# A change to a kernel

A Trainium2 kernel in raw Bass. Each change is traced through the code before it is run; then its result is given, and at the end why.

## The inputs

From the reference program:

~~~python
D_MODEL = 1024
BATCH = 1
SEQ = 256
DEPTH = 2
N_MIXERS = 2
N_META = 16
D_FF = 2816
CONV_WIDTH = 3
HEAD_DIM = 64
V_DIM = 2 * HEAD_DIM
N_HEADS = D_MODEL // (2 * HEAD_DIM)
ROT_DIM = HEAD_DIM // 4
ROPE_THETA = 500000.0
Q_BLOCK = 128
FRONT_PAD = Q_BLOCK - N_META
N_CONV_LAYERS = (DEPTH + N_MIXERS - 1) // N_MIXERS
N_ATTN_LAYERS = DEPTH // N_MIXERS
NORM_EPS = 1e-6
SUBLN_EPS = 1e-5
NEG_INF = -1e30
DEPTH_2 = 1
HEAD_DIM_2 = 128
DSA_HEADS = 4
MOBA_HEADS = 4
IDX_HEADS = 8
IDX_DIM = 64
DSA_TOPK_MAX = 256
MOBA_BLOCK = 256
MOBA_TOPK = 3
D_FF_2 = -(-8 * D_MODEL // 768) * 256
ROPE_THETA_2 = 10000.0
EPS = 1e-6
NEG = -1e30
DSA_Q_BLOCK = 128
MOBA_Q_BLOCK = 32
DSA_W = DSA_HEADS * HEAD_DIM_2
MOBA_W = MOBA_HEADS * HEAD_DIM_2
IN_SIZES = (DSA_W, DSA_W, DSA_W, IDX_HEADS * IDX_DIM, IDX_DIM, IDX_HEADS,
            MOBA_W, MOBA_W, MOBA_W, D_MODEL, D_MODEL)
IN_W = sum(IN_SIZES)
N_MOD = 6
_drawn_inputs = setup_inputs
def setup_inputs(seed=0):
    out = dict(first_inputs(seed))
    for name, value in second_inputs(seed + 1).items():
        if name != "x":
            out[name + "_2"] = value
    return out
def setup_inputs(seed=0):
    import zlib
    import numpy as np
    out = dict(_drawn_inputs(seed))
    spreads = {}
    factors = {'attn_subln_g': 4.648,
     'ln_ffn2': 3.121,
     'b_mod_2': 3.16,
     'g_mix_norm_2': 8.0,
     'g_ffn_norm_2': 6.875,
     'g_q_dsa_2': 8.0,
     'g_k_dsa_2': 8.0,
     'g_q_moba_2': 8.0,
     'g_k_moba_2': 8.0}
    for name, (base, spread) in spreads.items():
        noise = np.random.default_rng([zlib.crc32(name.encode()), seed]).standard_normal(out[name].shape)
        drawn = base * np.exp(spread * noise) if base else spread * noise
        out[name] = __import__('jax').numpy.asarray(drawn.astype(out[name].dtype))
    for name, factor in factors.items():
        out[name] = (out[name] * factor).astype(out[name].dtype)
    return out
~~~

## The kernel

This version passes the check below. Parts that the changes do not touch are left out, as marked.

~~~python
import math
from contextlib import ExitStack
import numpy as np
import concourse.bass as bass
from concourse import mybir
F32, F32R, BF16 = mybir.dt.float32, mybir.dt.float32r, mybir.dt.bfloat16
ACT = mybir.ActivationFunctionType
ALU = mybir.AluOpType
AX = mybir.AxisListType
P = 128
D = 1024
KT = D // P
SEQ, META = 256, 16
TOK = SEQ + META
# ... lines 15 to 18 left out
GROUP = 4
# ... lines 20 to 48 left out
class Stage:
    def __init__(self, plan, name, units, tiles, tokens, k_outer, quad_banks=False, tail=False):
        self.name, self.units, self.tiles, self.T = name, units, tiles, tokens
        self.cols = SEQ + 2 if name == "gate_up" and plan["u"] > N_SHIFTED else tokens
        self.u0, self.t0 = plan["u"], plan["t"]
# ... lines 54 to 66 left out
        for n in range(units):
# ... lines 68 to 80 left out
            if last:
                done += 8 if k_outer else GROUP
# ... lines 83 to 86 left out
    def evicted(self, t):
        return t - self.e_shift
    def tile(self, g):
        if self.name != "w_in":
            return self.t0 + GROUP * g
        return self.t0 + GROUP * (g + 1 if g == 0 else g + 1 - ROW_GROUPS)
    def bank(self, t):
        first = 2 * GROUP if self.name == "w_in" else GROUP
        return (t - self.t0) % 4 if self.quad and t >= self.t0 + first else (t + self.shift) % 8
def build(nc, w_units, mod_units, x_in, vectors, constants, tables2, out):
    ctx = ExitStack()
    with ctx:
# ... lines 99 to 107 left out
        for layer in range(2):
# ... lines 109 to 115 left out
            else:
                stage("qkv", "qkv", 12, 24, TOK, False, True)
# ... lines 118 to 121 left out
        plan["shift"] = GROUP
# ... lines 123 to 131 left out
        for key, n_silu, n_event, n_tiles, x in (
                (("up", 0), 11, 11, FT, 8), ("conv_in", 0, 4, 8, 8), (("up", 1), 11, 11, FT, 8),
                (("up", 2), 11, 11, FT, 8), ("qkv", 0, 4, 8, 8), (("up", 3), 11, 11, FT, 8),
# ... lines 135 to 155 left out
        qk1 = at("qk1", free1 + 4 * TOK * 4, [P, 2, 4, TOK])
# ... lines 157 to 160 left out
        KB = 1024
# ... lines 162 to 168 left out
        gates = at("gates", 32 * KB, [P, 16, SEQ])
# ... lines 170 to 226 left out
        ps = ctx.enter_context(nc.psum_tensor("ps", [P, 8, 512], F32))
# ... lines 228 to 233 left out
        S = {n: sem(n) for n in (
            "hi_ready", "lo_ready", "hi_piece", "lo_piece", "eps_ready", "lam_product", "warm_ready", "warmed", "weights_used", "tile_done", "tile_evicted",
# ... lines 236 to 254 left out
        QK_GROUP, V_GROUP = (0, 2, 3, 5), (1, 4)
        ROW_BANKS = ((0, 1), (2, 3))
# ... lines 257 to 302 left out
        def _(gp):
# ... lines 304 to 307 left out
            for u in range(MOD_UNITS):
# ... lines 309 to 312 left out
                if u == 3 * MOD_PER:
                    gp.wait_ge(S["x_ready"], X0["qkv"] + 1)
# ... lines 315 to 324 left out
        def _(pe):
            c = Count()
            def three_pass(dst, slot, col, hi, lo, start, stop):
                wh, wl = w_hi[:, slot, col:col + P], w_lo[:, slot, col:col + P]
                pe.matmul(dst, wh, hi, start=start, stop=False)
                pe.matmul(dst, wh, lo, start=False, stop=False)
                return pe.matmul(dst, wl, hi, start=False, stop=stop)
            def hi_passes(dst, slot, col, hi):
                pe.matmul(dst, w_hi[:, slot, col:col + P], hi, start=True, stop=False)
                pe.matmul(dst, w_lo[:, slot, col:col + P], hi, start=False, stop=False)
            def wait_bank(st, t, shift=0):
                n = st.evicted(t - (3 if st.quad else 7))
                if t < st.t0 + 8:
                    if st.after_tail:
                        return
                    if st.first_fresh:
                        n = st.evicted(st.t0)
                elif st.name == "w_in" and t < st.t0 + 3 * GROUP:
                    m = t - st.t0 - 2 * GROUP
                    rows_free(ROW_GROUPS - 2 + m // 2, m % 2)
                    return
                pe.wait_ge(S["tile_evicted"], n + shift)
# ... lines 347 to 355 left out
            def group(st, g, xs, i=0, x_base=None, bank_busy=None, between=None, halves=(0, 1)):
                for half in halves:
# ... lines 358 to 361 left out
                    for kk in range(4):
                        k = 4 * half + kk
                        hi_first = x_base is not None and k == 0 and st.u0 > 0
                        if hi_first:
                            pe.wait_ge(S["x_hi_ready"], x_base + 1)
                            for m in range(GROUP):
# ... lines 368 to 378 left out
                        if hi_first:
                            for m in range(GROUP):
# ... lines 381 to 383 left out
                        for m in range(0 if not hi_first else GROUP, GROUP):
# ... lines 385 to 389 left out
                            ins = three_pass(ps[:, st.bank(t), 0:st.cols], u % RING, (kk * GROUP + m) * P,
# ... lines 391 to 398 left out
            def paired(st, g, xs, bank_busy=None, between=None, halves=(0, 1)):
                for half in halves:
                    u = st.u0 + 2 * g + half + (1 if st.name == "w_in" else 0)
                    pe.wait_ge(S["lo_ready"], u + 1)
                    for n in range(8):
                        kk, pair = n % 4, n // 4
                        k = 4 * half + kk
                        for m in (2 * pair, 2 * pair + 1):
# ... lines 407 to 411 left out
                            ins = three_pass(ps[:, st.bank(t), 0:st.cols], u % RING, (kk * GROUP + m) * P,
# ... lines 413 to 515 left out
            def second_group(st, part, jobs=None):
# ... lines 517 to 519 left out
                for n in range(8):
                    k, pair = n % 4, n // 4
                    for m in (2 * pair, 2 * pair + 1):
                        t = st.t0 + GROUP + m
# ... lines 524 to 526 left out
                        ins = three_pass(ps[:, st.bank(t), 0:st.cols], u % RING, (k * GROUP + m) * P,
# ... lines 528 to 535 left out
                        for job in jobs.get(n // 2, ()):
                            job()
                ins.then_inc(S["weights_used"], 1)
                (paired if st.quad else group)(st, 1, (x_hi, x_lo), between=jobs, halves=(1,))
            def first_groups(st, x_base, part=None):
                group_0(st, x_base, part)
                second_group(st, part)
            def gate_up(n, x_base, part=None):
                st = stages["up", n]
                first_groups(st, x_base, part)
                with pe.Fori(0, 4) as i:
                    group(st, 2, (x_hi, x_lo), i)
                    group(st, 3, (x_hi, x_lo), i)
                group(st, 10, (x_hi, x_lo))
            pe.wait_ge(S["warm_ready"], 1)
            for n in range(WARM):
                ins = pe.matmul(ps[:, 0, 0:TOK], ident_b[:, :], mask[:, :], start=True, stop=True)
            ins.then_inc(S["warmed"], 1)
            gate_up(0, 0)
            k_outer(stages["down", 0], (a_hi, a_lo), A0["up", 0])
            conv = stages["conv_in"]
            stats(stages["down", 0], conv)
            first_groups(conv, X0["conv_in"], 0)
            with pe.Fori(0, 2) as i:
                group(conv, 2, (x_hi, x_lo), i)
                group(conv, 3, (x_hi, x_lo), i)
            k_outer(stages["conv_out"], (a_hi, a_lo), A0["conv_in"])
            stats(stages["conv_out"], stages["up", 1])
            gate_up(1, X0["up", 1])
            k_outer(stages["down", 1], (a_hi, a_lo), A0["up", 1])
            stats(stages["down", 1], stages["up", 2])
            gate_up(2, X0["up", 2], 1)
            k_outer(stages["down", 2], (a_hi, a_lo), A0["up", 2])
            qkv = stages["qkv"]
            stats(stages["down", 2], qkv)
            def bank7_free():
                for name, n in (("v_stored", c.now("turned")), ("rotation_read", c.now("rotated")),
                                ("head_std", c.now("head_sums")), ("act_in_ready", I0["qkv"] + c.now("head_spread"))):
                    if n:
                        pe.wait_ge(S[name], n)
            def turn(g, w):
                at_token = (0, META, META + P)[w]
                bank7_free()
                pe.wait_ge(S["tile_evicted"], qkv.evicted(qkv.t0 + GROUP * (V_GROUP[g] + 1)))
                for m in range(4):
                    ins = pe.transpose(ps[:, 7, m * P:(m + 1) * P], v1_T[:, m, at_token:at_token + P], ident)
                ins.then_inc(S["turned"], 1)
                c.up("turned")
            def rot(g, m, bank=7):
                if g == 0 and m == 0:
                    pe.wait_ge(rope1_loaded, 32)
                if bank == 7:
# ... lines 588 to 594 stand in the diff
                g, j, qt = s // 4, s // 2 % 2, s % 2
                n = META + P * (qt + 1)
                pe.wait_ge(S["qk_ready"], 4 * g + 2 + 2 * j)
                if s:
                    pe.wait_ge(S["probs_ready"], 2 * s)
                at_q = META + P * qt
                for comp in range(2):
                    rows = slice(64 * comp, 64 * comp + 64)
                    pe.matmul(ps[:, 4 + comp, 0:n], qk1[rows, g % 2, j, at_q:at_q + P],
                              qk1[rows, g % 2, 2 + j, 0:n], start=True, stop=False)
                for comp in range(2):
                    ins = pe.matmul(ps[:, 4 + comp, n - P:n], ident_b[:, :], mask[:, TOK - P:TOK], start=False, stop=True)
                ins.then_inc(S["scored"], 1)
                c.up("scored")
            def turn_p(s):
                pe.wait_ge(S["weights_ready"], c.up("weights_ready"))
                if s:
                    pe.wait_ge(S["head_sq"], s)
                for w, at_key in enumerate((0, META, META + P)[:s % 2 + 2]):
                    ins = pe.transpose(ps[:, 6, w * P:(w + 1) * P], pair_b[:, 0, at_key:at_key + P], ident)
                ins.then_inc(S["p_turned"], 1)
                c.up("p_turned")
            def values(s):
                pe.wait_ge(S["pT_ready"], s + 1)
                n = s % 2 + 2
                pe.wait_ge(S["v_stored"], 3 * (s // 8) + n)
                for w in range(n):
                    ins = pe.matmul(ps[:, 6, 3 * P:4 * P], v1[:, w, s // 2, :], pT1[:, w, :],
                                    start=w == 0, stop=w == n - 1)
                ins.then_inc(S["pv_done"], 1)
                c.up("pv_done")
            def head_sums(squares, bank, columns=range(8), last=7):
                for n in columns:
                    ins = pe.matmul(ps[:, bank, n:n + 1], squares[:, n // 2, (n % 2) * P:(n % 2) * P + P], ones[:, 0:1],
                                    start=True, stop=True)
                if columns[-1] == last:
                    ins.then_inc(S["head_sums"], 1)
                    c.up("head_sums")
            def head_spread(heads, banks):
                pe.wait_ge(S["head_columns"], c.now("head_sums"))
                for h, bank in zip(heads, (b for b in banks for _ in range(2))):
                    for half in range(2):
                        n = 2 * h + half
                        ins = pe.matmul(ps[:, bank, (n % 4) * P:(n % 4) * P + P],
                                        head_col[:, 8 + n:9 + n].broadcast_to([P, P]), ident, start=True, stop=True)
                ins.then_inc(S["head_spread"], 1)
                c.up("head_spread")
            def subln_sums(half, columns=range(8), last=7):
                bank7_free()
                pe.wait_ge(S["head_sq"], 8 * half + columns[-1] + 1)
                c.n["head_sq"] = 8 * half + columns[-1] + 1
                head_sums(f, 7, columns, last)
# ... lines 647 to 651 left out
            group_0(qkv, X0["qkv"], 2)
            second_group(qkv, 2, {
                1: [lambda: rot(0, 0)], 2: [lambda: rot(0, 2)], 3: [lambda: rot(0, 1)], 4: [lambda: rot(0, 3)],
                7: [lambda: scores(0)]})
            paired(qkv, 2, xs, between={
# ... lines 657 to 662 left out
            paired(qkv, 3, xs, between={
# ... lines 664 to 667 left out
            paired(qkv, 4, xs, between={
# ... lines 669 to 674 left out
            paired(qkv, 5, xs, between={
# ... lines 676 to 687 left out
            def early_slab(k):
                pe.wait_ge(S["tile_evicted"], attn_out.evicted(attn_out.t0))
                slab(attn_out, a_in, A0["qkv"], k // 2, k % 2, early)
            def late_tile(i):
# ... lines 692 to 698 left out
                else:
                    pe.wait_ge(S["act_in_ready"], I0["qkv"] + 4)
# ... lines 701 to 706 left out
            def last_unit():
                u = attn_out.u0 + 3
                pe.wait_ge(S["lo_ready"], u + 1)
                for m in range(8):
                    for k in (6, 7):
                        if m == 0:
                            pe.wait_ge(S["a_ready"], A0["qkv"] + k + 1)
# ... lines 714 to 776 left out
            def key_and_weights():
                pe.wait_ge(S["tile_evicted"], w_in.evicted(w_in.t0 + GROUP))
# ... lines 779 to 788 left out
            def rotate_qi(r):
                pe.wait_ge(S["tile_evicted"], w_in.evicted(w_in.t0 + GROUP * 2))
# ... lines 791 to 803 left out
            def turn_tab(n):
                bank7_free()
                pe.wait_ge(S["tab_scaled"], n + 1)
                for comp in range(2):
                    for qt in range(2):
                        at_col = (2 * comp + qt) * P
                        ins = pe.transpose(ps[:, 7, at_col:at_col + P], gates[:, 2 * n + comp, qt * P:(qt + 1) * P], ident)
# ... lines 811 to 819 left out
            def rows(j, between):
                for half in range(2):
# ... lines 822 to 826 left out
                    for n, (kk, qt) in enumerate(order):
                        k = 4 * half + kk
                        wh, wl = (w[:, u % RING, 4 * P * kk:4 * P * (kk + 1)] for w in (w_hi, w_lo))
                        if k == 0 and j == 0:
                            pe.wait_ge(S["tile_evicted"], w_in.evicted(w_in.t0 + GROUP))
# ... lines 832 to 837 left out
                        dst = ps[:, ROW_BANKS[j % 2][qt], :]
                        xh, xl = (x[:, k, qt * P:(qt + 1) * P] for x in (x_hi, x_lo))
                        pe.matmul(dst, xh, wh, start=k == 0, stop=False)
                        pe.matmul(dst, xl, wh, start=False, stop=False)
                        ins = pe.matmul(dst, xh, wl, start=False, stop=k == KT - 1)
# ... lines 843 to 849 left out
            def first_gates(between):
                u = w_in.u0 + 15
                pe.wait_ge(S["lo_ready"], u + 1)
                for n in range(8):
                    k, pair = n % 4, n // 4
                    for m in (2 * pair, 2 * pair + 1):
# ... lines 856 to 858 left out
                        ins = three_pass(ps[:, w_in.bank(t), 0:SEQ], u % RING, (k * GROUP + m) * P,
# ... lines 860 to 864 left out
            def scores2(s):
                which, pair, qt = s // 4, s // 2 % 2, s % 2
# ... lines 867 to 874 left out
                for comp in range(2):
                    head = 2 * pair + comp
# ... lines 877 to 892 left out
            def values2(s):
                which, pair, n = s // 4, s // 2 % 2, s % 2 + 1
# ... lines 895 to 898 left out
                for comp in range(2):
                    for kt in range(n):
                        ins = pe.matmul(ps[:, 7, comp * P:comp * P + P], v[:, kt, 2 * pair + comp, :],
# ... lines 902 to 939 left out
        def _(dve):
# ... lines 941 to 950 left out
            def split_to(u_end):
                while nxt[0] < min(u_end, n_units):
                    if quarters[0]:
                        low_piece(4 - quarters[0])
                    else:
                        low_part(nxt[0])
                        nxt[0] += 1
# ... lines 958 to 968 left out
            def low_half():
                low_piece(2 if quarters[0] % 2 == 0 else 1)
            def bcast(row, T, n=2):
                return row[:, 0:T].unsqueeze(1).broadcast_to([P, n, T])
            def gated_eviction(n, g, i=0):
                st = stages["up", n]
                T, t, e = st.T, st.t0 + GROUP * g, E0["up", n] + g
# ... lines 976 to 981 left out
                dve.tensor_tensor(gate, ps[:, b:b + 2, 0:C], bcast(rstd, C), ALU.mult).then_inc(S["tile_evicted"], 2)
                dve.wait_ge(S["tile_done"], t + 4 + 8 * i)
                dve.tensor_tensor(up, ps[:, b + 2:b + 4, 0:C], bcast(rstd, C), ALU.mult).then_inc(S["tile_evicted"], 2)
                dve.wait_ge(S["tile_evicted"], st.evicted(t + 4) + 8 * i)
# ... lines 986 to 998 left out
            def gate_up(n):
                st = stages["up", n]
                for g in range(2):
                    split_to(st.u0 + 2 * g + 5)
                    gated_eviction(n, g)
                split_to(st.u0 + 9)
# ... lines 1005 to 1039 left out
            def down(n, mod_work=iter(())):
                st = stages["down", n]
                for n, u in enumerate(range(nxt[0], end_of(st) + 1)):
                    if n in (0, 1, 3, 4, 6, 7):
                        next(mod_work, None)
                    split_to(u + 1)
# ... lines 1046 to 1068 left out
            def tail(st, gain, nx, next_gain, shift=None, normed=True):
                T = st.T
                off = TOK - T
                split_to(nx.u0 + (1 if st is stages["attn_out"] else 2))
# ... lines 1073 to 1090 left out
            def update_and_prepare(T, off, gain, next_gain, shift, normed, nx, update=True, spread=None, src=None, between=None):
# ... lines 1092 to 1096 left out
                for m in range(8 + 2):
# ... lines 1098 to 1107 left out
                    if update and m < 8:
                        if normed:
                            scaled = pair_a[:, m % 2, 0:T]
                            dve.wait_ge(S["vec_chain"], n_v + m + 1)
                        else:
                            scaled = ps[:, src.bank(src.t0 + m), 0:T]
                            dve.wait_ge(S["tile_done"], src.t0 + m + 1)
                        dve.scalar_tensor_tensor(h[:, m, off:off + T], scaled, gain[:, m:m + 1], h[:, m, off:off + T],
# ... lines 1116 to 1148 left out
            def before_evictions(nx, part=None):
                split_to(nx.u0 + 4)
                root(nx.T, between=lambda: split_to(nx.u0 + 5))
# ... lines 1152 to 1157 left out
                split_to(nx.u0 + 5)
# ... lines 1159 to 1198 left out
            split_to(3)
# ... lines 1200 to 1208 left out
            split_to(4)
# ... lines 1210 to 1217 left out
            before_evictions(conv, part=0)
            for g in range(6):
                split_to(conv.u0 + 2 * g + 5)
                t = conv.t0 + GROUP * g
                b = t % 8
                if g < 4:
                    for q, dst in enumerate((pair_a, pair_b)):
                        dve.wait_ge(S["tile_done"], t + 2 + 2 * q)
                        dve.tensor_tensor(dst[:, :, :], ps[:, b + 2 * q:b + 2 * q + 2, 0:TOK], bcast(rstd, TOK),
                                          ALU.mult).then_inc(S["tile_evicted"], 2)
                    dve.wait_ge(S["tile_evicted"], conv.evicted(t + 4))
                    chain(dve.tensor_tensor(pair_a[:, :, :], pair_a[:, :, :], pair_b[:, :, :], ALU.mult))
                    taps = [V_CONV + 8 * j + 2 * g for j in range(3)]
                    for back in range(3):
                        for m in range(2):
                            y, w = f[:, 2 * g + m, back:TOK], vec[:, taps[2 - back] + m:taps[2 - back] + m + 1]
                            if back == 0:
                                ins = dve.tensor_scalar(y, pair_a[:, m, :], w, None, ALU.mult)
                            else:
                                ins = dve.scalar_tensor_tensor(y, pair_a[:, m, 0:TOK - back], w, y, ALU.mult, ALU.add)
                            if m == 0:
                                ins.then_inc(S["vec_chain"], 1)
                                c.up("vec_chain")
                            else:
                                chain(ins)
                else:
                    for q, dst in enumerate((pair_a, pair_b)):
                        k = 4 * (g - 4) + 2 * q
                        e = E0["conv_in"] + 2 * (g - 4) + q
                        dve.wait_ge(S["tile_done"], t + 2 + 2 * q)
                        if g == 5:
                            dve.wait_ge(S["a_ready"], A0["conv_in"] + 2 * q + 2)
                        dve.tensor_tensor(dst[:, :, :], ps[:, b + 2 * q:b + 2 * q + 2, 0:TOK], bcast(rstd, TOK),
                                          ALU.mult).then_inc(S["tile_evicted"], 2)
                        dve.wait_ge(S["tile_evicted"], conv.evicted(t + 2 + 2 * q))
                        dve.tensor_tensor(dst[:, :, :], dst[:, :, :], f[:, k:k + 2, :], ALU.mult)\
                           .then_inc(S["act_in_ready"], 1)
                    for q, src in enumerate((pair_a, pair_b)):
                        k = 4 * (g - 4) + 2 * q
                        dve.wait_ge(S["a_hi_ready"], E0["conv_in"] + 2 * (g - 4) + q + 1)
                        dve.tensor_tensor(a_lo[:, k:k + 2, 0:TOK], src[:, :, :], a_hi[:, k:k + 2, 0:TOK].bitcast(F32),
                                          ALU.subtract).then_inc(S["a_ready"], 2)
            tail(stages["conv_out"], ln(0, 3), stages["up", 1], ln(0, 4))
            before_evictions(stages["up", 1])
            gate_up(1)
            down(1, mod_part(1))
            up2 = stages["up", 2]
            tail(stages["down", 1], g_out[:, 8:16], up2, ln(1, 0))
            before_evictions(up2, part=1)
            gate_up(2)
            down(2, mod_part(2))
# ... lines 1269 to 1277 stand in the diff
                        ins = dve.tensor_tensor(dst[:, m:m + 2, :], ps[:, b:b + 2, 0:T], bcast(rstd, T), ALU.mult)
# ... lines 1279 to 1285 stand in the diff
                col = small[:, s % 4, :]
                dve.wait_ge(S["scored"], s + 1)
                chain(dve.tensor_reduce(col[:, 0:2], ps[:, 4:6, 0:n], AX.X, ALU.max))
                if by is None:
                    ins = dve.tensor_scalar(col[:, 2:4], col[:, 0:2], -scale, None, ALU.mult)
                else:
                    ins = dve.scalar_tensor_tensor(col[:, 2:4], col[:, 0:2], -1.0, by, ALU.mult, ALU.mult)
                ins.then_inc(S["max_ready"], 1)
            def factors():
                s = c.now("weights_ready")
                c.up("weights_ready")
                col = small[:, s % 4, :]
                dve.wait_ge(S["probs_ready"], 2 * s + 2)
                chain(dve.reciprocal(col[:, 6:8], col[:, 4:6]))
                return col
            def peak(s):
                maxima(META + P * (s % 2 + 1), 64 ** -0.5)
            def combine(s):
                n = META + P * (s % 2 + 1)
                col = factors()
                chain(dve.tensor_scalar(pair_a[:, 1, 0:n], pair_a[:, 1, 0:n], col[:, 7:8], lam[:, 5:6], ALU.mult, ALU.mult))
                if s:
                    dve.wait_ge(S["p_turned"], s)
                dve.scalar_tensor_tensor(pair_b[:, 0, 0:n], pair_a[:, 0, 0:n], col[:, 6:7], pair_a[:, 1, 0:n],
                                         ALU.mult, ALU.subtract).then_inc(S["weights_ready"], 1)
                c.up("p_turned")
            def rope(g, m, bank=7):
                x, turned = qk1[:, g % 2, m, :], f[:, 4 + m, :]
                if g == 0 and m == 0:
                    dve.wait_ge(rope1_loaded, 32)
                dve.wait_ge(S["rotated"], c.up("rotated"))
                dve.tensor_tensor(turned, ps[:, bank, 0:TOK], sin1, ALU.mult).then_inc(S["rotation_read"], 1)
                dve.tensor_tensor(x, x, cos1, ALU.mult).then_inc(S["vec_chain"], 1)
                dve.wait_ge(S["rotation_read"], c.up("rotation_read"))
                dve.wait_ge(S["vec_chain"], c.up("vec_chain"))
                dve.tensor_tensor(x, x, turned, ALU.add).then_inc(S["qk_ready"], 1)
            def head_roots(first=0, last=7):
                dve.wait_ge(S["head_std"], c.up("head_std"))
                dve.reciprocal(head_col[:, 8 + first:9 + last], head_col[:, first:last + 1]).then_inc(S["head_columns"], 1)
            def subln(r, bank=7):
                x = o1[:, 2 * r:2 * r + 2, :].rearrange("p a n -> p (a n)")
                dve.wait_ge(S["head_spread"], c.up("head_spread"))
                dve.scalar_tensor_tensor(x, x, g_out[:, 48:49], ps[:, bank, :], ALU.mult, ALU.mult)\
                   .then_inc(S["act_in_ready"], 1)
            def subln_lo(r):
                heads = slice(2 * r, 2 * r + 2)
# ... lines 1332 to 1339 stand in the diff
            low_half()
            rope(0, 2)
            rope(0, 1)
            low_half()
            rope(0, 3)
            low_half()
            evict4(qkv, V_GROUP[0], v1_T[:, :, :], TOK, True)
            peak(0)
            low_half()
            combine(0)
            peak(1)
            low_half()
            combine(1)
# ... lines 1353 to 1362 stand in the diff
            rope(1, 2)
            rope(1, 1)
            rope(1, 3)
# ... lines 1366 to 1374 stand in the diff
            rope(2, 0)
            combine(6)
            low_half()
            peak(7)
            rope(2, 2)
            combine(7)
            rope(2, 1)
            low_half()
            rope(2, 3)
            low_half()
            dve.wait_ge(S["turned"], 3)
            evict4(qkv, V_GROUP[1], v1_T[:, :, :], TOK, True)
            peak(8)
            head_roots()
            low_half()
            combine(8)
            peak(9)
            low_half()
            combine(9)
# ... lines 1394 to 1405 stand in the diff
            peak(12)
            head_roots(0, 3)
            rope(3, 1)
            combine(12)
            low_half()
            peak(13)
            rope(3, 3)
            combine(13)
            peak(14)
            subln(2)
            combine(14)
            subln_lo(2)
            peak(15)
            low_half()
            combine(15)
            low_half()
            head_roots(4, 7)
            subln(3)
            subln_lo(3)
            tail(stages["attn_out"], ln(1, 3), stages["up", 3], ln(1, 4))
            before_evictions(stages["up", 3])
            gate_up(3)
            down(3, mod_part(3))
            w_in = stages["w_in"]
            second_gains(0)
            tail(stages["down", 3], g_out[:, 24:32], w_in, gain2[:, 0:8], shift=mod[:, 0:8])
            def rotation(dst, which, x, r=None):
                cos, sin = tab[:, 2 * which, :], tab[:, 2 * which + 1, :]
                dve.wait_ge(S["rotated"], c.up("rotated"))
                if r is None:
                    swapped = ps[:, 3, 0:SEQ]
                else:
                    x, dst = x[:, 2 * r:2 * r + 2, :], dst[:, 2 * r:2 * r + 2, :]
                    cos, sin = bcast(cos, SEQ), bcast(sin, SEQ)
                    swapped = ps[:, 7, :].rearrange("p (a n) -> p a n", a=2)
                ins = dve.tensor_tensor(dst, swapped, sin, ALU.mult)
                if r is None:
                    for qt in range(2):
                        ins = dve.tensor_scalar(wi[:, qt, :], ps[:, 3, SEQ + qt * P:SEQ + qt * P + 8], IDX_SCALE,
                                                None, ALU.mult)
                ins.then_inc(S["rotation_read"], 1)
                dve.tensor_tensor(x, x, cos, ALU.mult).then_inc(S["vec_chain"], 1)
                dve.wait_ge(S["rotation_read"], c.up("rotation_read"))
                dve.wait_ge(S["vec_chain"], c.up("vec_chain"))
                dve.tensor_tensor(x, x, dst, ALU.add).then_inc(S["roped"], 1)
                c.up("roped")
            def idx_add(r):
                qt, heads = ((0, range(8)), (1, range(4)), (1, range(4, 8)))[r]
                n = P * (qt + 1)
                dve.wait_ge(S["idx_relu"], r + 1)
                src = (work1, work2)[r % 2][:, :, :].rearrange("p a n -> p (a n)")
                for b, i in enumerate(heads):
# ... lines 1458 to 1466 left out
                x = score[:, qt, 0:P * (qt + 1)]
                for _ in range(times):
                    chain(dve.max(top8[:, :], x))
                    chain(dve.match_replace(x, top8[:, :], x, TAKEN))
            def select(qt):
                n = P * (qt + 1)
                x = score[:, qt, 0:n]
                chain(dve.tensor_scalar(x, x, TAKEN / 2, NEG, ALU.is_gt, ALU.mult))
                dve.tensor_tensor(sel[:, qt, 0:n], x, mask[:, META + P - P * qt:META + P - P * qt + n],
                                  ALU.add).then_inc(S["sel_ready"], 1)
            def scale_tables():
                for n in range(4):
                    dve.tensor_scalar(gates[:, 2 * n:2 * n + 2, :], tab[:, 0:2, :], vec[:, V_GQK + ROW_GAIN[n]:V_GQK + ROW_GAIN[n] + 1],
                                      None, ALU.mult).then_inc(S["tab_scaled"], 1)
            def row_roots(n, qt=None):
                first, end = (0, 8) if qt is None else (4 * qt, 4 * qt + 4)
                dve.wait_ge(S["head_std"], c.up("head_std"))
                dst = q_col[:, n // 2, :] if n % 2 == 0 else head_col[:, 8 + first:8 + end]
                dve.reciprocal(dst, head_col[:, first:end]).then_inc(S["head_columns"], 1)
            def row_rope(n, qt):
                if n % 2 == 0:
                    j = ROW_QK[n]
                    src = ps[:, ROW_BANKS[j % 2][qt], :].rearrange("p (a n) -> p a n", a=HEADS2)
                    dve.wait_ge(S["row_sums"], 2 * n + qt + 1)
                else:
                    src = row_k[:, qt, :, :]
                    dve.wait_ge(S["row_scaled"], n - 1 + qt + 1)
                dve.wait_ge(S["tab_stored"], 4)
                if n or qt:
                    dve.wait_ge(S["row_roped"], 2 * n + qt)
                straight, crossed, dst = row_parts[:, 0, :, :], row_parts[:, 1, :, :], row_out[:, qt, :, :]
                cos, sin = (bcast(row_tab[:, n, comp, qt, :], P, HEADS2) for comp in range(2))
                dve.tensor_tensor(straight, src, cos, ALU.mult).then_inc(S["vec_chain"], 1)
                dve.tensor_tensor(crossed, src, sin, ALU.mult).then_inc(S["row_products"], 1)
                dve.wait_ge(S["vec_chain"], c.up("vec_chain"))
                dve.wait_ge(S["row_products"], c.up("row_products"))
                if n:
                    dve.wait_ge(S["rows_turned"], 2 * n - 2 + qt + 1)
                half = P // 2
                dve.tensor_tensor(dst[:, :, 0:half], straight[:, :, 0:half], crossed[:, :, half:P], ALU.subtract)
                dve.tensor_tensor(dst[:, :, half:P], straight[:, :, half:P], crossed[:, :, 0:half], ALU.add)\
                   .then_inc(S["row_roped"], 1)
            def peak2(s):
                first = 4 * (s % 2) + 2 * (s // 2 % 2)
                maxima(P * (s % 2 + 1), None, q_col[:, s // 4, first:first + 2])
            def normalise(s):
                n = P * (s % 2 + 1)
                col = factors()
                dve.wait_ge(S["p_turned"], c.now("p_turned"))
                for comp in range(2):
                    ins = dve.tensor_scalar(pair_b[:, comp, 0:n], pair_a[:, comp, 0:n], col[:, 6 + comp:7 + comp],
# ... lines 1518 to 1525 stand in the diff
            dve.wait_ge(S["tile_done"], w_in.t0 + 4)
            dve.tensor_copy(ki[:, :], ps[:, 0, 0:SEQ])
            dve.tensor_copy(wi_T[:, :], ps[:, 1, 0:SEQ]).then_inc(S["tile_evicted"], 4)
            dve.wait_ge(S["tile_evicted"], w_in.evicted(w_in.t0 + 4))
            split_to(u0 + 5)
            dve.wait_ge(tables_loaded, 16)
            rotation(work1[:, 0, :], 1, ki[:, :])
            scale_tables()
            split_to(u0 + 6)
            store(0, qi)
            rotation(work1, 1, qi, 0)
            low_half()
            rotation(work1, 1, qi, 1)
            low_half()
            idx_add(0)
            low_half()
            low_half()
            idx_add(1)
            low_half()
            low_half()
            idx_add(2)
            take_best(0, TOPK // 8 - 3)
            row_rope(0, 0)
            low_half()
            row_rope(0, 1)
            low_half()
            row_roots(0)
            low_half()
            take_best(0, 3)
            low_half()
            row_roots(1, 0)
            row_rope(1, 0)
            row_roots(1, 1)
            low_half()
            row_rope(1, 1)
            low_half()
            take_best(1, 2)
            low_half()
            low_half()
            peak2(0)
            low_half()
            normalise(0)
            peak2(1)
            low_half()
            normalise(1)
            take_best(1, 1)
            peak2(2)
            low_half()
            normalise(2)
            peak2(3)
            low_half()
            normalise(3)
            row_rope(2, 0)
            low_half()
            row_rope(2, 1)
            low_half()
            row_roots(2)
            low_half()
            row_roots(3, 0)
            take_best(1, 1)
            row_roots(3, 1)
            row_rope(3, 0)
            low_half()
            low_half()
            row_rope(3, 1)
            low_half()
            take_best(1, 1)
            take_best(1, TOPK // 8 - 5)
            for qt in range(2):
                select(qt)
            low_half()
            store(7, gates[:, 0:4, :])
            low_half()
            low_half()
            peak2(4)
            normalise(4)
            peak2(5)
            low_half()
            normalise(5)
# ... lines 1605 to 1621 stand in the diff
            dve.wait_ge(S["gate_ready"], 4)
            for m in range(0, 8, 2):
                t = dsa.t0 + m
                dve.wait_ge(S["tile_done"], t + 2)
                dve.tensor_tensor(gates[:, m:m + 2, :], ps[:, dsa.bank(t):dsa.bank(t) + 2, 0:SEQ], gates[:, m:m + 2, :],
                                  ALU.mult).then_inc(S["tile_evicted"], 2)
            split_to(end_of(moba) + 2)
            for n in range(4 + 2):
                if n < 4:
                    m = 2 * n
                    t = moba.t0 + m
                    dve.wait_ge(S["tile_done"], t + 2)
                    dve.tensor_tensor(gates[:, 8 + m:10 + m, :], ps[:, moba.bank(t):moba.bank(t) + 2, 0:SEQ], gates[:, 8 + m:10 + m, :],
                                      ALU.mult).then_inc(S["tile_evicted"], 2)
                if 1 <= n < 5:
                    m = 2 * (n - 1)
                    dve.wait_ge(S["tile_evicted"], moba.evicted(moba.t0 + m + 2))
                    dve.tensor_tensor(gates[:, m:m + 2, :], gates[:, m:m + 2, :], gates[:, 8 + m:10 + m, :],
                                      ALU.add).then_inc(S["act_in_ready"], 1)
                if n >= 2:
                    m = 2 * (n - 2)
                    dve.wait_ge(S["a_hi_ready"], E0["br"] + n - 2 + 1)
                    dve.tensor_tensor(z_lo[:, m:m + 2, :], gates[:, m:m + 2, :], z_hi[:, m:m + 2, :].bitcast(F32),
                                      ALU.subtract).then_inc(S["a_ready"], 2)
            second_gains(1)
            shift_columns(mod[:, 24:32])
            tail(w_out, mod[:, 16:24], stages["up", 4], gain2[:, 8:16], normed=False)
            before_evictions(stages["up", 4])
            gate_up(4)
            down(4)
            last = stages["down", 4]
            for m in range(8):
                dve.wait_ge(S["tile_done"], last.t0 + m + 1)
                dve.scalar_tensor_tensor(h[:, m, META:TOK], ps[:, last.bank(last.t0 + m), 0:SEQ], mod[:, 40 + m:41 + m],
                                         h[:, m, META:TOK], ALU.mult, ALU.add).then_inc(S["h_ready"], 1)
        @block.scalar
        def _(act):
            c = Count()
            nxt = [0]
            def high_part(u, i=0):
                act.wait_ge(raw_loaded[u % RING], 16 * (u // RING + 1) + 16 * i)
                if u >= RING:
                    name, n = used_by[u - RING]
                    act.wait_ge(S[name], n + (8 if name == "tile_done" else 2) * i)
                act.activation(w_hi[:, u % RING, :], raw[:, u % RING, :], ACT.Copy).then_inc(S["hi_ready"], 1)
            quarters = [0]
            def high_piece():
                u, first = nxt[0], quarters[0]
                if first == 0:
                    act.wait_ge(raw_loaded[u % RING], 16 * (u // RING + 1))
                    act.wait_ge(S[used_by[u - RING][0]], used_by[u - RING][1])
                cols = slice(first * UNIT // 4, (first + 1) * UNIT // 4)
# ... lines 1674 to 1678 left out
            def split_to(u_end):
                while nxt[0] < min(u_end, n_units):
                    high_part(nxt[0])
                    nxt[0] += 1
            def gated(n, g, i=0):
                st = stages["up", n]
                T, t = st.T, st.t0 + GROUP * g
                act.wait_ge(S["tile_evicted"], st.evicted(t + 2) + 8 * i)
# ... lines 1687 to 1695 left out
            def gate_up(n):
                st = stages["up", n]
                for g in range(2):
                    split_to(st.u0 + 2 * g + 5)
                    gated(n, g)
                split_to(st.u0 + 9)
# ... lines 1702 to 1721 left out
            def tail(st, nx, next_gain, full=False, normed=True):
                T = st.T
                off = TOK - T
                split_to(nx.u0 + (1 if st is stages["attn_out"] else 2))
# ... lines 1726 to 1737 left out
            def prepare(T, off, next_gain, full, bank, hi=x_hi, update=True, split_after=None):
                for m in range(8):
# ... lines 1740 to 1745 left out
                    if m == split_after:
                        split_to(1)
# ... lines 1748 to 1753 left out
            def before_evictions(nx, bank):
                split_to(nx.u0 + 5)
# ... lines 1756 to 1788 left out
            split_to(3)
# ... lines 1790 to 1794 left out
            split_to(4)
            root(TOK, side_bank(stages["up", 0]))
            split_to(5)
# ... lines 1798 to 1802 left out
            for g in range(6):
                split_to(conv.u0 + 2 * g + 5)
# ... lines 1805 to 1809 left out
            up1, up2, qkv, up3, w_in = (stages["up", 1], stages["up", 2], stages["qkv"], stages["up", 3], stages["w_in"])
# ... lines 1811 to 1816 left out
            tail(stages["down", 2], qkv, ln(1, 2))
            before_evictions(qkv, side_bank(qkv))
# ... lines 1819 to 1854 left out
            def subln_hi(r):
                heads = slice(2 * r, 2 * r + 2)
                act.wait_ge(S["act_in_ready"], I0["qkv"] + r + 1)
                act.activation(a_hi_s[:, heads, :], o1[:, heads, :], ACT.Copy).then_inc(S["a_hi_ready"], 1)
            def split():
                split_to(nxt[0] + 1)
# ... lines 1861 to 1959 left out
            def store_rows(n, qt):
                dst = qkv2[("q_b", "k_b", "q_a", "k_a")[n]]
                act.wait_ge(S["rows_turned"], 2 * n + qt + 1)
                act.activation(dst[:, :, qt * P:(qt + 1) * P], ps[:, 7, :].rearrange("p (a n) -> p a n", a=HEADS2),
# ... lines 1964 to 1968 left out
            def relu(r):
# ... lines 1970 to 1972 left out
                dst = (work1, work2)[r % 2][:, :, :].rearrange("p (b a) n -> p b (a n)", b=2)
                act.activation(dst, ps[:, 4:6, :], ACT.Relu).then_inc(S["idx_relu"], 1)
# ... lines 1975 to 1998 left out
            split_to(w_in.u0 + 6)
# ... lines 2000 to 2082 left out
            for k in range(4):
                act.wait_ge(S["tile_evicted"], w_in.evicted(w_in.t0 + GROUP * (k + 3)))
                act.activation(gates[:, 4 * k:4 * k + 4, :], gates[:, 4 * k:4 * k + 4, :], ACT.Sigmoid)\
                   .then_inc(S["gate_ready"], 1)
            dsa, moba = stages["br_dsa"], stages["br_moba"]
            split_to(end_of(dsa) + 3)
            split_to(end_of(moba) + 3)
            for m in range(0, 8, 2):
                act.wait_ge(S["act_in_ready"], I0["br"] + m // 2 + 1)
                act.activation(z_hi[:, m:m + 2, :], gates[:, m:m + 2, :], ACT.Copy).then_inc(S["a_hi_ready"], 1)
# ... lines 2093 to 2099 left out
            split_to(n_units)
# ... lines 2101 to 2133 left out
def _layout(a):
# ... lines 2135 to 2137 left out
    def pairs(w, starts):
# ... lines 2139 to 2141 left out
    def gate_up(w):
        return grouped(pairs(w, [s for g in range(FT // 2) for s in (256 * g, FF + 256 * g)]))
    units = []
    for i in range(2):
        units += [gate_up(a["ffn1_w_gu"][i]), k_outer(a["ffn1_w_down"][i])]
        if i == 0:
            w = a["conv_w_in"][0]
            units += [grouped(np.concatenate([pairs(w, [s for g in range(4) for s in (D + 256 * g, 2 * D + 256 * g)]),
                                              w[:, 0:D]], axis=1)),
                      k_outer(a["conv_w_out"][0])]
        else:
            w = a["attn_w_qkv"][0]
            v = 2 * D
            units += [grouped(pairs(w, [0, D, v, v + 256, 256, D + 256, 512, D + 512, v + 512, v + 768, 768, D + 768])),
# ... lines 2156 to 2193 left out
~~~

## The check

Each version is built for the chip and then run in the instruction-level simulator with its race detector on. The run must end, and the outputs must be finite and agree with the reference within bounds. A version can fail by a data race, a semaphore race, a deadlock, NaN or inf, wrong values, a read of memory that it has not written, or a refusal by the build. The simulator fills memory that was never written with NaN and refuses most reads of bytes that still belong to an earlier tile. The race detector takes semaphore waits and drains, with what follows from them, as order. Queue order serves between TensorE's matmuls and transposes, except in the row-tile case below; on another engine it does not order a compute instruction's write after an earlier compute instruction's read, whatever the distance. It also counts as data races, when nothing orders them, two engines on one PSUM bank and 32-partition quadrant, reads included; two matmuls from different row tiles of one tiling mode into one bank and quadrant; and two Pool instructions in which different Q7 cores both read or both write the same 16 partitions, the cores being counted from each operand's start partition. A wait on an engine's compute instruction covers its earlier compute instructions. Most reads of SBUF or PSUM bytes last written under another tensor's name are refused, padding included.

## Change 1, to the kernel above

~~~diff
--- before.py
+++ after.py
@@ -588,7 +588,7 @@
                     bank7_free()
                 else:
                     pe.wait_ge(S["probs_ready"], 2 * c.now("scored"))
-                pe.wait_ge(S["tile_evicted"], qkv.evicted(qkv.t0 + GROUP * (QK_GROUP[g] + 1)))
+                pe.wait_ge(S["tile_evicted"], qkv.evicted(qkv.t0 + GROUP * QK_GROUP[g] + (2 if g > 0 and m < 2 else 4)))
                 pe.matmul(ps[:, bank, 0:TOK], rot1, qk1[:, g % 2, m, :], start=True, stop=True).then_inc(S["rotated"], 1)
                 c.up("rotated")
             def scores(s):
@@ -1269,9 +1269,9 @@
             qkv = stages["qkv"]
             tail(stages["down", 2], g_out[:, 16:24], qkv, ln(1, 2))
             before_evictions(qkv, part=2)
-            def evict4(st, g, dst, T, scaled):
+            def evict4(st, g, dst, T, scaled, pairs=(0, 1)):
                 t = st.tile(g)
-                for m in (0, 2):
+                for m in (2 * pair for pair in pairs):
                     b = st.bank(t + m)
                     dve.wait_ge(S["tile_done"], t + m + 2)
                     if scaled:
@@ -1279,7 +1279,7 @@
                     else:
                         ins = dve.tensor_copy(dst[:, m:m + 2, :], ps[:, b:b + 2, 0:T])
                     ins.then_inc(S["tile_evicted"], 2)
-                dve.wait_ge(S["tile_evicted"], st.evicted(t + 4))
+                dve.wait_ge(S["tile_evicted"], st.evicted(t + 2 * pairs[-1] + 2))
             def maxima(n, scale, by=None):
                 s = c.now("scored")
                 c.up("scored")
@@ -1332,8 +1332,8 @@
                 dve.wait_ge(S["a_hi_ready"], E0["qkv"] + r + 1)
                 dve.tensor_tensor(a_lo_s[:, heads, :], o1[:, heads, :], a_hi_s[:, heads, :].bitcast(F32),
                                   ALU.subtract).then_inc(S["a_ready"], 2)
-            def evict_qk(g):
-                evict4(qkv, QK_GROUP[g], qk1[:, g % 2, :, :], TOK, True)
+            def evict_qk(g, pairs=(0, 1)):
+                evict4(qkv, QK_GROUP[g], qk1[:, g % 2, :, :], TOK, True, pairs)
             evict_qk(0)
             low_half()
             rope(0, 0)
@@ -1353,10 +1353,11 @@
             peak(2)
             combine(2)
             peak(3)
-            low_half()
+            evict_qk(1, (0,))
             combine(3)
             low_half()
-            evict_qk(1)
+            evict_qk(1, (1,))
+            low_half()
             low_half()
             rope(1, 0)
             low_half()
@@ -1366,9 +1367,10 @@
             peak(4)
             low_half()
             combine(4)
+            evict_qk(2, (0,))
             peak(5)
             low_half()
-            evict_qk(2)
+            evict_qk(2, (1,))
             combine(5)
             low_half()
             peak(6)
@@ -1394,12 +1396,13 @@
             peak(10)
             combine(10)
             subln(0)
+            evict_qk(3, (0,))
             peak(11)
             low_half()
             subln(1)
             combine(11)
             subln_lo(0)
-            evict_qk(3)
+            evict_qk(3, (1,))
             rope(3, 0)
             rope(3, 2, bank=4)
             subln_lo(1)
@@ -1518,8 +1521,8 @@
                                             None, ALU.mult)
                 ins.then_inc(S["weights_ready"], 1)
                 c.up("p_turned")
-            def store(g, dst):
-                evict4(w_in, g, dst[:, :, :], SEQ, False)
+            def store(g, dst, pairs=(0, 1)):
+                evict4(w_in, g, dst[:, :, :], SEQ, False, pairs)
             u0 = w_in.u0
             split_to(u0 + 4)
             mod_evict(3, 2)
@@ -1605,17 +1608,21 @@
             peak2(6)
             low_half()
             normalise(6)
+            store(8, gates[:, 4:8, :], (0,))
             peak2(7)
-            store(8, gates[:, 4:8, :])
+            store(8, gates[:, 4:8, :], (1,))
             normalise(7)
+            split_to(u0 + 23)
+            store(9, gates[:, 8:12, :], (0,))
             split_to(u0 + 24)
-            store(9, gates[:, 8:12, :])
-            split_to(u0 + 26)
+            store(9, gates[:, 8:12, :], (1,))
+            split_to(u0 + 25)
             for which in range(2):
                 heads = slice(4 * which, 4 * which + 4)
                 dve.wait_ge(S["a_hi_ready"], E0["w_in"] + which + 1)
                 dve.tensor_tensor(o2_lo[:, heads, :], f[:, heads, 0:SEQ], o2_hi[:, heads, :].bitcast(F32),
                                   ALU.subtract).then_inc(S["a_ready"], 4)
+            split_to(u0 + 26)
             store(10, gates[:, 12:16, :])
             dsa, moba, w_out = stages["br_dsa"], stages["br_moba"], stages["w_out"]
             split_to(end_of(dsa) + 3)
~~~

### Trace

1. Hunks in order.
   - `rot`: the `tile_evicted` wait becomes +2 for `g > 0 and m < 2`, otherwise +4.
   - `evict4`: a `pairs` argument, and its closing wait becomes `t + 2 * pairs[-1] + 2`.
   - `evict_qk`: passes `pairs` on.
   - DVE order: `evict_qk(1, (0,))` goes before `combine(3)` and one `low_half()` moves later. `evict_qk(2, (0,))` goes before `peak(5)`, and `evict_qk(3, (0,))` before `peak(11)`.
   - `store`: takes `pairs`. `store(8)` and `store(9)` are split, and the `split_to` calls run 23, 24, 25, 26 instead of 24, 26.
   - Touched: PSUM banks 0 to 3, `qk1`, `gates`, `tile_done`, `tile_evicted`, and the low-part splitting.

2. Eviction counts. With `pairs=(0,)`, m is 0: DVE waits `tile_done` for t+2, evicts tiles t and t+1, adds 2, and waits for `evicted(t + 2)`. With `(1,)`, m is 2: it waits t+4, adds 2, and waits for `evicted(t + 4)`. The default runs m = 0, 2 and ends at t+4 as before. DVE's order is still group 0, 1 (V), 2, 3, 4 (V), 5, with pair 0 before pair 1. So each value of `tile_evicted` still names the same tiles.

3. Does `rot` read `qk1` too early? `qk1[:, g % 2, m, :]` with m = 0 or 1 is pair 0, whose eviction makes the count `t0 + 4*QK_GROUP[g] + 2`. For g = 1 that is t0 + 10, the first two tiles of group 2. m = 2, 3 keeps the +4. The pair 1 eviction that may run alongside writes other bytes. `bank7_free()`, or the `probs_ready` wait for bank 4, still guards the output bank. Closed by `(2 if g > 0 and m < 2 else 4)`.

4. Does an earlier eviction overwrite `qk1` bytes still in use?
   - g = 1 writes half 1 for the first time in this stage.
   - g = 2 writes half 0, last read by `scores(3)`. `peak(4)` already waited `S["scored"]` for 5, which covers it, and the ropes of group 0 lead to those scores through `qk_ready`.
   - g = 3 writes half 1, last read by `scores(7)`. `peak(10)` has waited `scored` for 11.
   The reads are ordered by semaphore, not by queue.

5. Could PE overwrite a bank DVE is reading? qkv is built with the quad flag, and from t0 + 4 its bank is `(t - self.t0) % 4`: pair 0 in banks 0 and 1, pair 1 in 2 and 3. From t0 + 8 on, `wait_bank` asks for `evicted(t - 3)`, so such a tile t starts only after tile t-4 is counted. Since DVE adds 2 per instruction, reaching that count means the whole two-bank read has completed. The Trainium skill's PSUM page calls two engines in one bank and quadrant a collision; here they are in different banks.

6. Does the moved `low_half()` starve PE of a unit it needs for group 2's pair 0? `before_evictions` ends with `split_to(nx.u0 + 5)`, so units 0 to 4 are split. `paired` uses unit `u0 + 2*g + half`: group 2 needs 4 and 5. Before `peak(2)` DVE runs six `low_half()` calls: after `evict_qk(0)`, after `rope(0, 0)`, after `rope(0, 1)`, after `rope(0, 3)`, after `peak(0)` and after `peak(1)`. At two quarters each, that is units 5, 6 and 7. Group 2 has its last unit before the new wait, and group 3 has 6 and 7. The moved call belongs to unit 8, which group 4 uses.

7. Later groups. Three calls stand around the split eviction of group 2 in both versions, so the total is unchanged. Sixteen halves have run by the V eviction of group 4, covering units 5 to 12; group 5 needs 10 and 11. `evict_qk(2, (0,))` comes ahead of one `low_half()`, but group 3's units 6 and 7 are long ready. No starvation.

8. Can the new DVE waits form a cycle with PE's jobs? Pair 0 of a `paired` group finishes in half 1 at n = 3, and pair 1 at n = 7. Before `combine(3)` DVE now waits for group 2's pair 0. A cycle needs a PE job before that point that waits on `combine(3)`, namely `turn_p(3)`. The job dictionaries are left out, so this cannot be closed outright. `scores(3)` must precede group 3's first `wait_bank`, or the passing code would hang, since it evicted group 2 only after `peak(3)` and `combine(3)`. In group 2 PE must also serve `turn_p(0)` to `turn_p(2)` and `scores(1)` to `scores(3)`, so `turn_p(3)` before the midpoint of half 1 would be unusually early.

9. The same question for group 3. `evict_qk(2, (0,))` now precedes `peak(5)`. The cycle would need `scores(6)`, which waits `probs_ready` 12, before group 3's pair 0 ends. `scores(4)` first needs `qk_ready` 6, hence `rope(1, 0)` and `rope(1, 2)`, which follow the full eviction of group 2. Two scores and a softmax chain would have to fit ahead of that midpoint. The printed lines show no such job.

10. Group 5. `evict_qk(3, (0,))` precedes `peak(11)`, `subln(1)` and `combine(11)`. A PE job needing one of these before group 5's pair 0 ends would be `turn_p(11)`, or a reuse of bank 7 after the second `head_spread`. `rot(3, ...)` follows the eviction anyway, by its own wait. `scores(12)` depends on `rope(3, ...)`. The dictionary is left out, and nothing printed places `turn_p(11)` so early.

11. `store(8)`. ACT's `GROUP * (k + 3)` puts `store(7)` at t0 + 8, so 8, 9 and 10 start at t0 + 12, 16 and 20. `gates[:, 4:8, :]` held scaled tables before; `row_rope` waited `tab_stored` 4, and those transposes precede that. Only pair 0 moves ahead of `peak2(7)`. `normalise(7)` followed the whole of `store(8)` already, so PE could not have needed it within group 8. `peak2(7)` only leads to the softmax of the last s, and no later `scores2` waits on it.

12. `split_to` in the w_in tail. Group 9 uses `u0 + 19` and `u0 + 20`, and group 10 uses `u0 + 21` and `u0 + 22`. `split_to(u0 + 23)` covers index 22, so pair 0 of group 9 has its weights. `split_to(u0 + 24)` still precedes pair 1, where it used to precede the whole store, so its ring wait meets PE with more banks free. The `a_lo` subtraction now needs only 25, and 26 still precedes `store(10)`. Each wait is weaker or equal at its place.

13. ACT's sigmoid waits `evicted(t0 + 4*(k + 3))`, the end of a whole group; half an eviction does not release it. The pair slices have the same shapes and dtypes as before, so the operands stay legal. The bytes are written under the same names.

14. Weighing. No data race, semaphore reuse or stale read was found. The only open exposure is a cycle through the unprinted job dictionaries in groups 2, 3 and 5 (hang). The riskiest new access is `rot` reading `qk1` pair 0 while pair 1 is still being evicted, closed by the +2 count. The forecast is that the version passes, with a hang as the remaining risk.

Verdict before the run: it passes the check (chance of passing: 82 in 100).

### Result

The version passed the check.

## Why change 1 passed

A near version failed with a data race:

~~~text
PsumBankConflict: PSUM bank conflict (core 0): PE WRITE(ps) and the earlier DVE READ(ps) both use PSUM bank 7, partitions 0-31, and nothing orders them: the earlier instruction is DVE instruction #674 and engine PE is only synchronized with DVE instructions through #673.
Prior Instruction I-11303 : DVE TensorTensor out=[dt.float32@qk1_56_set+544:[[2176, 128], [1, 544]]] in=[dt.float32@ps_set+3072:[[4096, 128], [512, 2], [1, 272]], dt.float32@rstd_87_set:[[272, 128], [0, 2], [1, 272]]] op=AluOpType.mult  update:S[tile_evicted]+=2
[cut]
~~~

From that version to this one:

~~~diff
--- before.py
+++ after.py
@@ -589,5 +589,5 @@
                 else:
                     pe.wait_ge(S["probs_ready"], 2 * c.now("scored"))
-                pe.wait_ge(S["tile_evicted"], qkv.evicted(qkv.t0 + GROUP * QK_GROUP[g] + (2 if m < 2 else 4)))
+                pe.wait_ge(S["tile_evicted"], qkv.evicted(qkv.t0 + GROUP * QK_GROUP[g] + (2 if g > 0 and m < 2 else 4)))
                 pe.matmul(ps[:, bank, 0:TOK], rot1, qk1[:, g % 2, m, :], start=True, stop=True).then_inc(S["rotated"], 1)
                 c.up("rotated")
~~~

The most fragile access is the write that `rot` makes to PSUM bank 7, not its read of `qk1`. Later QK groups take `(t - self.t0) % 4`, so pair 1 sits in banks 2 and 3, clear of `rot`'s bank 7 or 4. Group 0 is below `first = ... GROUP` and takes `(t + self.shift) % 8`.

The near version's message shows where that puts its pair 1. The read starts at `ps_set+3072`, and 3072 / 512 = 6, with two banks of step 512, so banks 6 and 7. Its output at `qk1` +544 = 2 × 272 is m = 2. Only group 0 fits: group 3 also fills that `qk1` half, but from banks 2 and 3.

With `(2 if m < 2 else 4)`, a group 0 `rot` was released after pair 0, and nothing ordered PE's write to bank 7 after the read by DVE instruction #674. The PE instruction is not named in the part of the message shown; it is likely `rot(0, 0)`. `bank7_free()` waits for other readers of bank 7, not for this eviction.

`(2 if g > 0 and m < 2 else 4)` keeps +4 for group 0, the order that the kernel before the change also had. The rule is in the message, in the check and in the Trainium skill's PSUM page: two engines on one bank and quadrant must be ordered.

On a chip. No chip run of this version is shown, and a pass in the simulator leaves that open.

The trace in hindsight. The forecast was right, but its chosen main risk was wrong.
- Step 1, "PSUM banks 0 to 3": `rot` also writes bank 7, or 4.
- Step 3, "still guards the output bank": `bank7_free()` has no wait on `tile_evicted`; for group 0 the +4 does that work.
- Step 12, "The `a_lo` subtraction": the code writes `o2_lo`.
- Step 14, "riskiest new access is `rot` reading `qk1` pair 0": it is the write to bank 7, closed by `g > 0`.

Step 5 treats only the quad banks, leaving out group 0's banks 6 and 7. Steps 8 to 10 rested on left-out job dictionaries; the pass settles their hang doubts for the simulator. The recounts in steps 2, 4, 6 and 7 stand.

To carry over. When a wait on a PSUM eviction is shortened to half a group, check not only the evicted data but also which bank the released matmul writes, computing the other half's banks separately for the first group if its bank formula differs.
